# A change to a kernel

A Trainium2 kernel in raw Bass. Each change is traced through the code before it is run; then its result is given, and at the end why.

## The inputs

From the reference program:

~~~python
D_MODEL = 1024
BATCH = 1
SEQ = 1024
DEPTH = 1
CHUNK = 64
N_Q_HEADS = 8
N_KV_HEADS = 2
GQA_GROUP = N_Q_HEADS // N_KV_HEADS
HEAD_DIM = 64
ATT_WIDTH = N_Q_HEADS * HEAD_DIM
ATT_KV_WIDTH = N_KV_HEADS * HEAD_DIM
WINDOW = 128
BAND_CHUNKS = WINDOW // CHUNK
ROPE_THETA = 10000.0
DN_HEADS = 4
DN_HEAD_DIM = 128
DN_WIDTH = DN_HEADS * DN_HEAD_DIM
DN_QKV = 3 * DN_WIDTH
CONV_K = 4
D_FF = 4 * D_MODEL
N_BRANCHES = 2
IN_SPLITS = (ATT_WIDTH, ATT_KV_WIDTH, ATT_KV_WIDTH, DN_QKV, DN_HEADS, DN_HEADS, DN_WIDTH, N_BRANCHES * D_MODEL)
IN_COLS = int(sum(IN_SPLITS))
SPLIT_POINTS = tuple(int(v) for v in np.cumsum(IN_SPLITS)[:-1])
DEEPNORM_ALPHA = (2 * DEPTH) ** 0.25
DEEPNORM_BETA = (8 * DEPTH) ** -0.25
LN_EPS = 1e-5
RMS_EPS = 1e-6
kernel_name = "hybrid_swa_sink_gated_deltanet_deepnorm"
_drawn_inputs = setup_inputs
def setup_inputs(seed: int = 0) -> dict:
    key = jax.random.key(seed)
    ks = jax.random.split(key, 16)
    L = DEPTH
    nrm = jax.random.normal
    x = nrm(ks[0], (BATCH, SEQ, D_MODEL), jnp.float32)
    w_in = nrm(ks[1], (L, D_MODEL, IN_COLS), jnp.float32) * D_MODEL ** -0.5
    attn_sink = nrm(ks[2], (L, N_Q_HEADS), jnp.float32) * 0.5
    conv_w = nrm(ks[3], (L, CONV_K, DN_QKV), jnp.float32) * CONV_K ** -0.5
    a_log = jnp.log(jax.random.uniform(ks[4], (L, DN_HEADS), jnp.float32, minval=1.0, maxval=16.0))
    dt = jnp.exp(jax.random.uniform(ks[5], (L, DN_HEADS), jnp.float32, minval=math.log(1e-3), maxval=math.log(1e-1)))
    dt_bias = dt + jnp.log(-jnp.expm1(-dt))
    dn_norm_w = 1.0 + 0.1 * nrm(ks[6], (L, DN_HEAD_DIM), jnp.float32)
    w_branch_attn = nrm(ks[7], (L, ATT_WIDTH, D_MODEL), jnp.float32) * ATT_WIDTH ** -0.5
    w_branch_dn = nrm(ks[8], (L, DN_WIDTH, D_MODEL), jnp.float32) * DN_WIDTH ** -0.5
    w_out = nrm(ks[9], (L, D_MODEL, D_MODEL), jnp.float32) * (D_MODEL ** -0.5) * DEEPNORM_BETA
    ln1_g = 1.0 + 0.1 * nrm(ks[10], (L, D_MODEL), jnp.float32)
    ln1_b = 0.02 * nrm(ks[11], (L, D_MODEL), jnp.float32)
    w_up = nrm(ks[12], (L, D_MODEL, D_FF), jnp.float32) * D_MODEL ** -0.5
    w_down = nrm(ks[13], (L, D_FF, D_MODEL), jnp.float32) * (D_FF ** -0.5) * DEEPNORM_BETA
    ln2_g = 1.0 + 0.1 * nrm(ks[14], (L, D_MODEL), jnp.float32)
    ln2_b = 0.02 * nrm(ks[15], (L, D_MODEL), jnp.float32)
    return {'x': x, 'w_in': w_in, 'attn_sink': attn_sink, 'conv_w': conv_w, 'a_log': a_log, 'dt_bias': dt_bias, 'dn_norm_w': dn_norm_w, 'w_branch_attn': w_branch_attn, 'w_branch_dn': w_branch_dn, 'w_out': w_out, 'ln1_g': ln1_g, 'ln1_b': ln1_b, 'w_up': w_up, 'w_down': w_down, 'ln2_g': ln2_g, 'ln2_b': ln2_b}
def setup_inputs(seed=0):
    import zlib
    import numpy as np
    out = dict(_drawn_inputs(seed))
    spreads = {}
    factors = {'attn_sink': 8.0, 'a_log': 3.564, 'dn_norm_w': 3.307, 'ln1_b': 2.714, 'ln2_b': 2.878}
    for name, (base, spread) in spreads.items():
        noise = np.random.default_rng([zlib.crc32(name.encode()), seed]).standard_normal(out[name].shape)
        drawn = base * np.exp(spread * noise) if base else spread * noise
        out[name] = __import__('jax').numpy.asarray(drawn.astype(out[name].dtype))
    for name, factor in factors.items():
        out[name] = (out[name] * factor).astype(out[name].dtype)
    return out
~~~

## The kernel

This version passes the check below. Parts that the changes do not touch are left out, as marked.

~~~python
from contextlib import ExitStack
import numpy as np
import concourse.bass as bass
from concourse import mybir
F32 = mybir.dt.float32
F32R = mybir.dt.float32r
I32 = mybir.dt.int32
ALU = mybir.AluOpType
ACT = mybir.ActivationFunctionType
AX = mybir.AxisListType.X
P = 128
D = 1024
S = 1024
KT = D // P
NT = S // P
HALF = S // 2
CH = 64
HD = 64
NH = 4
FF = 4 * D
N_DN, N_DZ, N_Q, N_K, N_GATE = 12, 4, 4, 1, 16
# ... lines 22 to 24 left out
B_GATE = B_DZ + N_DZ
# ... lines 26 to 31 left out
NP = NF // 2
# ... lines 33 to 39 left out
PAD = CH
# ... lines 41 to 44 left out
SSCALE = float(HD) ** -0.5
BIG = 1e30
# ... lines 47 to 54 stand in the diff
UP_SLOT = [0, 1, 4, 5]
S_KB = [32, 36, 40, 44, 192, 196]
# ... lines 57 to 72 stand in the diff
    for q in range(4):
        cs[32 * q:32 * q + 32, 0, PAD:] = np.cos(ang).T
        cs[32 * q:32 * q + 32, 1, PAD:] = np.sin(ang).T * (1.0 if q % 2 else -1.0)
    mask = np.zeros((P, NT, 4), np.float32)
    mask[:, 0, 0] = -BIG
    return c, cs, mask
def hybrid_block(nc, A, out):
    with ExitStack() as ctx:
        base = 16512
        def at(name, kb, shape, dt=F32, extra=0):
            return nc.alloc_sbuf_tensor_at(name, shape, dt, offset=base + kb * KB + extra)
        def sem(name):
            return ctx.enter_context(nc.semaphore(name))
        park = nc.dram_tensor("park", [N_PARK, P, PAD + S], F32, kind="Internal").ap()
# ... lines 87 to 121 left out
        vn = workb("vn", 512, [P, NH, P])
        osb = workb("osb", 512, [P, NH, P])
        ys = workb("ys", 256, [P, NH, CH])
        o = [0]
        def worka(name, words, shape, dt=F32):
            r = at(name, 128, shape, dt, extra=o[0])
            o[0] += 4 * words
            assert o[0] <= 48 * KB
            return r
        rinv, vb, kq, att, kdec = [], [], [], [], []
        for p in range(2):
# ... lines 133 to 151 stand in the diff
        gtb = [at(f"gtb{q}", 84, [P, S], extra=8192 * q) for q in range(2)]
        mg = at("mg", 0, [P, NT, 2, KT, P], F32R)
# ... lines 154 to 158 left out
        wraw = [at(f"wraw{s_}", SLOT_KB[j] + 4, [P, KT, P]) for s_, j in enumerate(UP_SLOT)]
# ... lines 160 to 173 left out
        ring2h = [at(f"ring2h{s}", RING2_KB[s], [P, KT, P], F32R) for s in range(2)]
        ring2l = [at(f"ring2l{s}", RING2_KB[s] + 4, [P, KT, P], F32R) for s in range(2)]
# ... lines 176 to 182 stand in the diff
            r = at(name, 200, shape, dt, extra=o[0])
            o[0] += -(-4 * int(np.prod(shape[1:])) // 32) * 32
            assert o[0] <= 8056
            return r
        gs = [small(f"gs{p}", [P, NV]) for p in range(2)]
        convw = small("convw", [P, N_DN, 4])
        sink = small("sink", [P, NH])
# ... lines 190 to 207 left out
        lva, lrs, lnt, nmr = [at(name, 200, [P, NT], extra=5056 + 32 * i) for i, name in enumerate(("lva", "lrs", "lnt", "nmr"))]
        ps = [ctx.enter_context(nc.psum_tensor(f"ps{i}", [P, 512], F32)) for i in range(8)]
# ... lines 210 to 216 stand in the diff
            return ap.unsqueeze(1).to_broadcast([ap.shape[0], NH, ap.shape[1]])
        w_raw_in = [sem(f"w_raw_in{i}") for i in range(2)]
# ... lines 219 to 239 left out
        g_mm = sem("g_mm")
# ... lines 241 to 246 left out
        d_ok = sem("d_ok")
# ... lines 248 to 255 left out
        kt_ok = sem("kt_ok")
        tqn_mm = sem("tqn_mm")
        qt_ok = sem("qt_ok")
        eg_ok = sem("eg_ok")
        qegt_ok = sem("qegt_ok")
        kk_mm = sem("kk_mm")
        kq_mm = sem("kq_mm")
# ... lines 263 to 278 stand in the diff
        bt_in = sem("bt_in")
        bv_in = sem("bv_in")
# ... lines 281 to 349 left out
        waited = sem("waited")
# ... lines 351 to 360 left out
        def _(sp):
# ... lines 362 to 390 left out
            def load_v(t):
                if not (isinstance(t, int) and t == 0):
                    sp.wait_ge(pv_mm, 2 * t)
                for c in range(2):
                    sp.dma_start(vch[c][:, :], vpark[bass.ds(t * P + c * CH, P), :]).then_inc(bv_in, 16)
# ... lines 396 to 402 left out
            sp.dma_start(wavraw[:, :, :], A["wav"]).then_inc(wav_in, 16)
            for t in range(NT):
# ... lines 405 to 411 stand in the diff
            sp.dma_start(vpark[0:PAD, :], zero[0:PAD, :]).then_inc(pad_out, 16)
            sp.dma_start(park[B_K, :, 0:PAD], zero[:, 0:PAD]).then_inc(pad_out, 16)
# ... lines 414 to 478 left out
            def down_block(kind, i):
                f, half = 2 * i + (kind[1] == "2"), int(kind[2]) - 1
# ... lines 481 to 545 left out
        def _(pool):
            def split(m, rawslot, hi, lo, n=None):
# ... lines 548 to 553 left out
                for k in range(0, KT, 2):
                    ins = pool.tensor_tensor(lo[:, k:k + 2, :], src[:, k:k + 2, :], hi[:, k:k + 2, :].bitcast(F32), ALU.subtract)
# ... lines 556 to 561 left out
            def rope(t):
# ... lines 563 to 574 left out
                for e, r in enumerate((slice(0, CH), slice(CH, P))):
                    if e == 1:
                        pool.wait_ge(rope_low, t + 1)
                    for c in range(2):
                        ins = pool.tensor_tensor(qb[r, c, :, r], qraw[r, :, c * CH:(c + 1) * CH], qsw[r, :, c * CH:(c + 1) * CH], ALU.add)
# ... lines 580 to 616 left out
        def _(act):
            cp = lambda o_, i_: act.activation(o_, i_, ACT.Copy)
# ... lines 619 to 637 left out
            def store_dn(b, p):
                act.wait_ge(silu_ok, b + 1)
                dst = park[b, :, PAD:PAD + S] if isinstance(b, int) else park[bass.ds(b, 1), :, PAD:PAD + S].rearrange("a p s -> p (a s)")
# ... lines 641 to 660 left out
            def evac_half(b, h, bank, func, first=False):
# ... lines 662 to 664 left out
                act.activation(ub[h][:, :], ps[bank][:, :], func).then_inc(uni_out, 1)
                act.wait_ge(uni_out, 2 * b + (h + 1))
                dst = park[b, :, PAD + h * HALF:PAD + (h + 1) * HALF] if isinstance(b, int) else \
                    park[bass.ds(b, 1), :, PAD + h * HALF:PAD + (h + 1) * HALF].rearrange("a p s -> p (a s)")
                act.dma_start(dst, ub[h][:, :]).then_inc(ub_out[h], 16)
            for b in range(B_Q, B_DZ):
                for h in range(2):
                    evac_half(b, h, 2 * (b % 2) + h, ACT.Copy, first=(b == B_Q))
                if b == B_Q + 1:
# ... lines 674 to 678 left out
                    act.activation(gtmp[:, 2, :, :], gtmp[:, 2, :, :], ACT.Exp, scale=-1.0).then_inc(g_exp, 1)
# ... lines 680 to 682 left out
            act.activation(G[:, :, G_SDE:G_SDO + NH], G[:, :, G_SDE:G_SDO + NH], ACT.Exp).then_inc(g_dif, 1)
            for h in range(2):
                evac_half(B_DZ, h, 2 * (B_DZ % 2) + h, ACT.Silu)
            def a_scalars(t, p):
# ... lines 687 to 691 left out
                cp(gs[p][:, :], G[:, t, :] if isinstance(t, int) else G[:, bass.ds(t, 1), :].rearrange("p a v -> p (a v)")).then_inc(gs_ok, 1)
            def a_squares_q(t):
                act.wait_ge(trq_mm, t + 1)
                for h in range(NH):
                    act.activation(qn[:, h, :], C0h[:, h, :], ACT.Square, accum_out=ssa[:, h:h + 1])
            def a_squares_k(t):
                act.wait_ge(trk_mm, t + 1)
                for h in range(NH):
                    ins = act.activation(kn[:, h, :], C1h[:, h, :], ACT.Square, accum_out=ssa[:, NH + h:NH + h + 1])
# ... lines 701 to 729 stand in the diff
                    act.activation(pr[:, j, :], T0h[:, j, :], ACT.Exp, bias=nmx[:, j:j + 1], scale=SSCALE, accum_out=ssum[:, j:j + 1])
                act.activation(ses[:, :], sdf[:, :], ACT.Exp).then_inc(p_ok, 1)
            def b_pt(t, c):
                act.wait_ge(pt_mm, 2 * t + (c + 1))
                cp(prt[:, :, :], T0h).then_inc(pt_ok, 1)
            def b_ya(t, c):
                act.wait_ge(pv_mm, 2 * t + (c + 1))
                cp(y[:, 0:NH, bass.ds(t * P + c * CH, CH)], T0[:, 0:NH * CH].rearrange("p (j q) -> p j q", j=NH)).then_inc(ya_ok, 1)
            def b_vn(t, c):
                act.wait_ge(vn_mm, 2 * t + (c + 1))
                r = slice(c * CH, (c + 1) * CH)
                cp(vn[r, :, :], (C0h, C1h)[c][r]).then_inc(vn_ok, 1)
            def b_osq(t):
                act.wait_ge(o_mm, 2 * t + 2)
                for r, bank in ((slice(CH, P), O0h), (slice(0, CH), C0h)):
                    for h in range(NH):
                        ins = act.activation(osb[r, h, :], bank[r, h, :], ACT.Square, accum_out=ssb[r, h:h + 1])
                ins.then_inc(osq_ok, 1)
            def step(t, a, n, p, fill):
# ... lines 749 to 755 stand in the diff
                if t is not None: b_ya(t, 0)
                if a is not None: a_t1(a, p)
                if t is not None: b_osq(t)
# ... lines 759 to 781 stand in the diff
                evac_half(B_DZ + 1, h, h, ACT.Silu)
            def z_fill(i):
# ... lines 784 to 786 left out
            step(None, 0, 1, 0, z_fill)
            with act.Fori(0, NT // 2 - 1) as i:
                step(2 * i, 2 * i + 1, 2 * i + 2, 1, gate_fill(2 * i))
# ... lines 790 to 793 left out
            for h in range(2):
                for k in range(2 * NH):
# ... lines 796 to 801 left out
                    cp(yh[:, k, sl], y[:, k, sl]).then_inc(ysp_h, 1)
            for c in range(KT):
# ... lines 804 to 807 left out
                for h in range(2):
                    act.wait_ge(mg_a, 2 * c + h + 1)
                    cp(mg[:, 4 * h:4 * h + 4, 0, c, :], gta[q][:, h * HALF:(h + 1) * HALF].rearrange("p (t s) -> p t s", t=4)).then_inc(mg_h, 1)
            def norm(t):
                act.wait_ge(st_ok, t + 1)
                act.activation(acc[:, t, 1, :], acc[:, t, 0, :], ACT.Identity, bias=nmr[:, t:t + 1], scale=lrs[:, t:t + 1]).then_inc(nrm_ok, 1)
            def x1_hi(t):
                for n in range(2):
                    act.wait_ge(x1t_mm, 2 * t + n + 1)
                    cp(x1[:, t, 0, 4 * n:4 * n + 4, :], hv(ps[4 + 2 * (t % 2) + n])).then_inc(x1h_ok, 1)
# ... lines 818 to 893 left out
        def _(dve):
            done = {"n": 0, "base": 0}
            def chain(ins):
                ins.then_inc(chain_step, 1)
                done["n"] += 1
                dve.wait_ge(chain_step, done["base"] + done["n"])
# ... lines 900 to 923 left out
            def conv(b, p, first):
# ... lines 925 to 929 left out
                for k in range(1, 4):
                    ins = dve.scalar_tensor_tensor(out=cacc[p][:, :], in0=cb[p][:, k:k + S], scalar=w(k), in1=cacc[p][:, :], op0=ALU.mult, op1=ALU.add)
                    if k < 3:
                        chain(ins)
                    else:
                        ins.then_inc(conv_ok, 1)
# ... lines 936 to 953 left out
            tt(G[:, :, G_RAW:G_RAW + NH], gz, gtmp[:, 5, 0, :].unsqueeze(1).to_broadcast([P, NT, NH]), ALU.mult).then_inc(g_raw, 1)
            dve.wait_ge(g_mm, 3)
            tv = lambda bank, r=slice(0, P): bank[r, 0:NT * NH].rearrange("p (t h) -> p t h", t=NT)
            chain(dve.tensor_copy(G[:, :, G_CUM:G_CUM + NH], tv(T0)))
            chain(dve.tensor_copy(G[:, :, G_SDE:G_SDE + NH], tv(C0)))
            chain(dve.tensor_copy(G[:, :, G_SDO:G_SDO + NH], tv(C1)))
            chain(tt(G[0:CH, :, G_EGL:G_EGL + NH], G[0:CH, :, G_SDE:G_SDE + NH], G[0:CH, :, G_CUM:G_CUM + NH], ALU.subtract))
            tt(G[CH:P, :, G_EGL:G_EGL + NH], G[CH:P, :, G_SDO:G_SDO + NH], G[CH:P, :, G_CUM:G_CUM + NH], ALU.subtract).then_inc(g_eg, 1)
            dve.wait_ge(g_dif, 1)
            chain(tt(G[:, :, G_NBEG:G_NBEG + NH], G[:, :, G_BETA:G_BETA + NH], G[:, :, G_EG:G_EG + NH], ALU.mult))
            dve.tensor_scalar(G[:, :, G_NBEG:G_NBEG + NH], G[:, :, G_NBEG:G_NBEG + NH], -1.0, None, ALU.mult).then_inc(g_all, 1)
            dve.wait_ge(pad_out, 32)
# ... lines 966 to 978 stand in the diff
                newton(ssa[:, :], nwy[:, :], nwt[:, :])
                chain(dve.tensor_scalar(nwy[:, 0:NH], nwy[:, 0:NH], QSCALE, None, ALU.mult))
            def a_qn(t):
                tt(qn[:, :, :], C0h, bc(nwy[:, 0:NH], P), ALU.mult).then_inc(qn_ok, 1)
            def a_kn(t, p):
                chain(tt(kn[:, :, :], C1h, bc(nwy[:, NH:2 * NH], P), ALU.mult))
                tt(kdec[p][:, :, :], kn[:, :, :], bc(sc(p, G_EGL), P), ALU.mult).then_inc(kn_ok, 1)
            def a_vb(t, p):
                dve.wait_ge(trv_mm, t + 1)
                tt(vb[p][:, :, :], C0h, bc(sc(p, G_BETA), P), ALU.mult).then_inc(vb_ok, 1)
            def a_eargs(t, p):
# ... lines 990 to 1024 stand in the diff
                    chain(dve.tensor_scalar(T0h[:, :, 0:CH], T0h[:, :, 0:CH], gs[p][:, G_MASK:G_MASK + 1], None, ALU.add))
                chain(dve.tensor_reduce(smx[:, :], T0h, AX, ALU.max))
                chain(dve.scalar_tensor_tensor(out=mx[:, :], in0=smx[:, :], scalar=SSCALE, in1=sink[:, :], op0=ALU.mult, op1=ALU.max))
                chain(dve.tensor_scalar(nmx[:, :], mx[:, :], -1.0, None, ALU.mult))
                tt(sdf[:, :], sink[:, :], mx[:, :], ALU.subtract).then_inc(sm_ok, 1)
            def b_prob(t, c):
# ... lines 1031 to 1033 left out
                tt(pr[:, :, :], pr[:, :, :], bc(srd[:, :], P), ALU.mult).then_inc(pn_ok, 1)
            def b_x(t, c, p):
                dve.wait_ge(ks_mm, 2 * t + (c + 1))
                r = slice(c * CH, (c + 1) * CH)
                for h in range(NH):
                    ins = dve.scalar_tensor_tensor(out=xs[r, h, :], in0=(O0h, C0h)[c][r, h, :], scalar=gs[p][r, G_NBEG + h:G_NBEG + h + 1],
                                                   in1=vb[p][r, h, :], op0=ALU.mult, op1=ALU.add)
                ins.then_inc(x_ok, 1)
            def b_state(t, c, p):
                dve.wait_ge(ds_mm, 2 * t + (c + 1))
                g = G_SDE if c == 0 else G_SDO
                for h in range(NH):
                    ins = dve.scalar_tensor_tensor(out=st[:, h, :], in0=st[:, h, :], scalar=gs[p][:, g + h:g + h + 1],
                                                   in1=C1h[:, h, :], op0=ALU.mult, op1=ALU.add)
                ins.then_inc(s_ok, 1)
            def b_on(t):
# ... lines 1050 to 1053 left out
                tt(osb[0:CH, :, :], C0h[0:CH], bc(nwu[0:CH, :], P), ALU.mult).then_inc(on_ok, 1)
            def b_yd(t):
                dve.wait_ge(ont_mm, t + 1)
                dve.wait_ge(bs_in, 16 * t + 16)
                for c in range(2):
                    ins = dve.scalar_tensor_tensor(out=y[:, NH:2 * NH, bass.ds(t * P + c * CH, CH)], in0=O0h[:, :, (1 - c) * CH:(2 - c) * CH],
                                                   scalar=dnw[:, 0:1], in1=szt[:, :, c * CH:(c + 1) * CH], op0=ALU.mult, op1=ALU.mult)
                ins.then_inc(yd_ok, 1)
            def step(t, a, n, p, base):
                done["base"], done["n"] = base, 0
                if t is not None: b_x(t, 0, 1 - p)
                if t is not None: b_max(t, 0, 1 - p)
                if a is not None: a_eargs(a, p)
                if t is not None: b_state(t, 0, 1 - p)
                if t is not None: b_prob(t, 0)
                if t is not None: b_x(t, 1, 1 - p)
                if a is not None: a_m(a, p)
                if t is not None: b_state(t, 1, 1 - p)
                if t is not None: b_max(t, 1, 1 - p)
                if a is not None: a_ys(a, 1)
                if a is not None: a_r(a, 1, p)
                if n is not None: a_d(n, 1 - p)
                if t is not None: b_prob(t, 1)
                if t is not None: b_on(t)
                if a is not None: a_ys(a, 2)
                if a is not None: a_r(a, 2, p)
                if a is not None: a_ys(a, 3)
                if n is not None: a_norm(n)
                if a is not None: a_r(a, 3, p)
                if n is not None: a_qn(n)
                if a is not None: a_ys(a, 4)
                if t is not None: b_yd(t)
# ... lines 1086 to 1091 stand in the diff
            a_d(0, 0)
# ... lines 1093 to 1102 stand in the diff
            assert counts == (PER, PER), counts
            base = base1 + PER * (NT - 2)
            base += step(NT - 2, NT - 1, None, 1, base)
            base += step(NT - 1, None, None, 0, base)
            done["base"], done["n"] = base, 0
            for h in range(2):
                for k in range(2 * NH):
                    sl = slice(h * HALF, (h + 1) * HALF)
                    dve.wait_ge(ysp_h, 8 * h + k + 1)
                    tt(yl[:, k, sl], y[:, k, sl], yh[:, k, sl].bitcast(F32), ALU.subtract).then_inc(ysp_l, 1)
            for c in range(KT):
                q = c % 2
                dve.wait_ge(sg_ok, c + 1)
                for h in range(2):
# ... lines 1117 to 1120 left out
                    tt(gta[q][:, sl], gta[q][:, sl], gtb[q][:, sl], ALU.add).then_inc(mg_a, 1)
                    dve.wait_ge(mg_h, 2 * c + h + 1)
                    tt(mg[:, 4 * h:4 * h + 4, 1, c, :], gta[q][:, sl].rearrange("p (t s) -> p t s", t=4),
                       mg[:, 4 * h:4 * h + 4, 0, c, :].bitcast(F32), ALU.subtract).then_inc(mg_l, 1)
# ... lines 1125 to 1133 left out
            def combine(t):
                dve.wait_ge(x_in[t], 32)
                for n in range(2):
                    dve.wait_ge(oz_mm, 2 * t + n + 1)
                    bank = 2 * t + n if t < 4 else 2 * (t % 2) + n
                    ns = slice(n * 512, (n + 1) * 512)
                    dve.scalar_tensor_tensor(out=acc[:, t, 0, ns], in0=xres[t][:, ns], scalar=ALPHA, in1=ps[bank][:, :],
                                             op0=ALU.mult, op1=ALU.add).then_inc(z_ok, 1)
# ... lines 1142 to 1193 left out
            def t_add(kind, i):
                b = lambda k: down[k][i][:, :]
                dve.wait_ge(ta_ok, NP * (T_ADDS.index(kind) - 1) + i + 1) if kind != "T1" else None
                if kind == "T1":
                    ins = tt(b("B12"), b("B12"), b("B11"), ALU.add)
                elif kind == "T2":
                    ins = tt(b("B12"), b("B12"), b("B22"), ALU.add)
                elif kind == "T3":
                    ins = tt(b("B11"), b("B12"), b("B11"), ALU.subtract)
                else:
                    ins = tt(b("B12"), b("B12"), b("B21"), ALU.add)
# ... lines 1205 to 1231 left out
            FLUSH = [(0, 0, ALU.add, True), (1, 1, ALU.add, True), (0, 1, ALU.subtract, True), (0, 1, ALU.add, False),
                     (1, 1, ALU.subtract, False), (0, 0, ALU.add, False), (1, 0, ALU.add, True)]
            def flush(j, t):
                r, half, op, fresh = FLUSH[j]
                z, bank = quad(r, t, half), ps[4 * (1 - j % 2) + t][:, :]
# ... lines 1237 to 1247 left out
            def deviation2(a, b):
                for t in range(a, b):
                    ins = dve.bn_aggr(bmv[:, t, :], bst[:, t, :, :].rearrange("p a b -> p (a b)"))
# ... lines 1251 to 1291 left out
        def _(pe):
            mm = pe.matmul
# ... lines 1294 to 1322 left out
                project(2 * i + 1, 1, 2, 2)
            project(16, 0, 0, 2)
# ... lines 1325 to 1333 stand in the diff
                    self.blocks, self.pos, self.lag1 = blocks, 0, lag1
                def __call__(self, n):
                    for _ in range(n):
                        j, r = divmod(self.pos, 48)
                        if j >= len(self.blocks):
# ... lines 1339 to 1349 left out
                        ins = mm(ps[h][:, :], w, x_, start=(r == 0), stop=(r == 23))
                        if r == 23:
                            ins.then_inc(uni_mm, 1)
                        self.pos += 1
            def trans(bank, src):
                for h in range(NH):
                    last = pe.transpose(bank[:, h, :], src(h), ident)
                return last
            def a_grow(t, p):
# ... lines 1359 to 1361 left out
                trans(C1h, lambda h: gs[p][:, G_CUM + h:G_CUM + h + 1].to_broadcast([P, P])).then_inc(grow_mm, 1)
            def a_trq(t):
# ... lines 1364 to 1366 left out
                trans(C0h, lambda h: dnt[:, h, :]).then_inc(trq_mm, 1)
            def a_trk(t):
                pe.wait_ge(eg_ok, t + 1)
                trans(C1h, lambda h: dnt[:, NH + h, :]).then_inc(trk_mm, 1)
            def a_trv(t):
                pe.wait_ge(qn_ok, t + 1)
                trans(C0h, lambda h: dnt[:, 2 * NH + h, :]).then_inc(trv_mm, 1)
            def a_trn(t):
                if isinstance(t, int) and t == 0:
                    pe.wait_ge(uni_out, 2 * 18)
                else:
                    pe.wait_ge(a_done, t)
                pe.wait_ge(kn_ok, t + 1)
                trans(A1h, lambda h: kn[:, h, :]).then_inc(tkn_mm, 1)
                pe.wait_ge(qn_ok, t + 1)
                trans(A0h, lambda h: qn[:, h, :]).then_inc(tqn_mm, 1)
# ... lines 1383 to 1419 stand in the diff
                    pe.wait_ge(ya_ok, 2 * t + c)
                for j in range(NH):
                    last = mm(T0h[:, j, :], qb[:, c, j, :], kr[:, c * CH:c * CH + P], start=True, stop=True)
                last.then_inc(sc_mm, 1)
            def b_pt(t, c):
                pe.wait_ge(pn_ok, 2 * t + (c + 1))
                trans(T0h, lambda j: pr[:, j, :]).then_inc(pt_mm, 1)
# ... lines 1427 to 1433 left out
            def b_ks(t, c, p):
                if c == 0:
                    pe.wait_ge(qegt_ok, t + 1)
# ... lines 1437 to 1447 left out
            def b_vn(t, c, p):
                r = slice(c * CH, (c + 1) * CH)
                if c == 0:
                    pe.wait_ge(a_done, t + 1)
                pe.wait_ge(x_ok, 2 * t + (c + 1))
                pe.sem_inc(waited, 1)
                for h in range(NH):
                    last = mm((C0h, C1h)[c][r, h, :], rinv[p][r, h, :], xs[r, h, :], start=True, stop=True)
                last.then_inc(vn_mm, 1)
            def b_ds(t, c, p):
                r = slice(c * CH, (c + 1) * CH)
                other = slice((1 - c) * CH, (2 - c) * CH)
                pe.wait_ge(vn_ok, 2 * t + (c + 1))
                for h in range(NH):
# ... lines 1462 to 1468 stand in the diff
                trans(O0h, lambda h: osb[:, h, :]).then_inc(ont_mm, 1)
            def step(t, a, n, p, fill, f):
# ... lines 1471 to 1474 left out
                fill(f[0])
# ... lines 1476 to 1490 left out
                fill(f[5])
                if a is not None: a_y(a, 1, p)
                fill(f[6])
                if a is not None: a_u(a, 1, p)
                if n is not None: a_grow(n, q)
# ... lines 1496 to 1530 stand in the diff
            z1(4)
            a_trq(0)
# ... lines 1533 to 1538 left out
            step(None, 0, 1, 0, Fill([(19, 1), (20, 0)], lambda j: 1), full)
            gates = lambda t: Fill([(2 * t + B_GATE, 1), (2 * t + (B_GATE + 1), 0)], lambda j: 1)
            with pe.Fori(0, NT // 2 - 1) as i:
# ... lines 1542 to 1548 stand in the diff
                pe.wait_ge(w_ready, b + 1)
                for h in range(2):
                    sl = slice(h * HALF, (h + 1) * HALF)
# ... lines 1552 to 1576 left out
            def out_tile(t, inside=None):
                bank = 2 * (t % 2)
# ... lines 1579 to 1630 left out
            def product(n, t, first, final):
                outp = ps[4 * (1 - n // NP % 2) + t][:, :]
# ... lines 1633 to 1657 left out
def kernel(x, w_in, attn_sink, conv_w, a_log, dt_bias, dn_norm_w, w_branch_attn, w_branch_dn, w_out, ln1_g, ln1_b, w_up, w_down, ln2_g, ln2_b):
# ... lines 1659 to 1673 left out
    c, rope, mask = constants()
# ... lines 1675 to 1687 left out
    ins = {k: nc.dram_tensor("in_" + k, list(v.shape), mybir.dt.from_np(v.dtype), kind="ExternalInput").ap() for k, v in arrays.items()}
# ... lines 1689 to 1692 left out
~~~

## The check

Each version is built for the chip and then run in the instruction-level simulator with its race detector on. The run must end, and the outputs must be finite and agree with the reference within bounds. A version can fail by a data race, a semaphore race, a deadlock, NaN or inf, wrong values, a read of memory that it has not written, or a refusal by the build. The simulator fills memory that was never written with NaN and refuses most reads of bytes that still belong to an earlier tile. The race detector takes semaphore waits and drains, with what follows from them, as order. Queue order serves between TensorE's matmuls and transposes, except in the row-tile case below; on another engine it does not order a compute instruction's write after an earlier compute instruction's read, whatever the distance. It also counts as data races, when nothing orders them, two engines on one PSUM bank and 32-partition quadrant, reads included; two matmuls from different row tiles of one tiling mode into one bank and quadrant; and two Pool instructions in which different Q7 cores both read or both write the same 16 partitions, the cores being counted from each operand's start partition. A wait on an engine's compute instruction covers its earlier compute instructions. Most reads of SBUF or PSUM bytes last written under another tensor's name are refused, padding included.

## Change 1, to the kernel above

~~~diff
--- before.py
+++ after.py
@@ -47,8 +47,9 @@
 MAGIC = float(0x5F3759DF)
 G_RAW, G_CUM, G_BETA, G_NBEG, G_EG, G_EGL, G_SDE, G_SDO, G_MASK = 0, 4, 8, 12, 16, 20, 24, 28, 32
 NV = 36
-C_ID, C_UB, C_MU, C_ML, C_LV, C_ONE = 0, 1, 2, 3, 4, 10
-NC = 11
+M_MU, M_ML, M_ID, M_L0 = 0, 1, 2, 3
+NM = 9
+NCOL = 3 * P + NM * CH
 KB = 1024
 SLOT_KB = [160, 168, 64, 72, 184, 176, 80, 88]
 RING2_KB = [176, 184]
@@ -57,16 +58,15 @@
 def constants():
     i = np.arange(P)
     same = (i[:, None] // CH) == (i[None, :] // CH)
-    c = np.zeros((P, NC, P), np.float32)
-    c[:, C_ID] = np.eye(P)
-    c[:, C_UB] = same & (i[:, None] <= i[None, :])
-    c[:, C_MU] = np.where(same & (i[:, None] <= i[None, :]), 0.0, -BIG)
-    c[:, C_ML] = np.where(same & (i[:, None] > i[None, :]), 0.0, BIG)
-    for l in range(6):
-        b = 1 << l
-        r, q = i[:, None] // b, i[None, :] // b
-        c[:, C_LV + l] = same & (r % 2 == 1) & (q == r - 1)
-    c[:, C_ONE] = 1.0
+    r, q = i[:, None] % CH, np.arange(CH)[None, :]
+    m = np.zeros((P, NM, CH), np.float32)
+    m[:, M_MU] = np.where(r <= q, 0.0, -BIG)
+    m[:, M_ML] = np.where(r > q, 0.0, BIG)
+    m[:, M_ID] = r == q
+    m[:, M_L0] = (r % 2 == 1) & (q == r - 1)
+    for l in range(1, 6):
+        m[:, M_L0 + l] = ((q >> l) % 2 == 1) & ((r >> l) == (q >> l) - 1)
+    c = np.concatenate([np.eye(P), same & (i[:, None] <= i[None, :]), np.ones((P, P)), m.reshape(P, NM * CH)], 1).astype(np.float32)
     inv = (np.float32(10000.0) ** (-np.arange(0, HD, 2, dtype=np.float32) / np.float32(HD))).astype(np.float32)
     ang = (np.arange(S, dtype=np.float32)[:, None] * inv[None, :]).astype(np.float32)
     cs = np.zeros((P, 2, PAD + S), np.float32)
@@ -133,19 +133,15 @@
             rinv.append(worka(f"rinv{p}", 256, [P, NH, CH]))
             vb.append(worka(f"vb{p}", 512, [P, NH, P]))
             kq.append(worka(f"kq{p}", 1024, [P, NH, 4, CH]))
-            att.append(worka(f"att{p}", 512, [P, NH, P]))
+            att.append(worka(f"att{p}", 256, [P, NH, CH]))
             kdec.append(worka(f"kdec{p}", 512, [P, NH, P]))
-        kt = worka("kt", 512, [P, NH, P])
         dnt = worka("dnt", 1536, [P, 3 * NH, P])
-        dd = worka("dd", 512, [P, NH, P])
+        dd, eml, emu, em0 = [worka(name, 256, [P, NH, CH]) for name in ("dd", "eml", "emu", "em0")]
         kn = worka("kn", 512, [P, NH, P])
         qn = worka("qn", 512, [P, NH, P])
         qeg = worka("qeg", 512, [P, NH, P])
         qt = worka("qt", 512, [P, NH, P])
-        mm_ = worka("mm", 512, [P, NH, P])
-        ml = worka("ml", 512, [P, NH, P])
-        rb = worka("rb", 512, [P, NH, P])
-        tb = worka("tb", 512, [P, NH, P])
+        mm_, ml, *tb = [worka(name, 256, [P, NH, CH]) for name in ("mm", "ml", "tb0", "tb1")]
         yh = at("yh", 96, [P, 2 * NH, S], F32R)
         yl = at("yl", 128, [P, 2 * NH, S], F32R)
         gta = [at(f"gta{q}", 80, [P, S], extra=8192 * q) for q in range(2)]
@@ -176,7 +172,7 @@
         slh = [at(f"slh{s}", SLOT_KB[s], [P, KT, P], F32R) for s in range(8)]
         sll = [at(f"sll{s}", SLOT_KB[s] + 4, [P, KT, P], F32R) for s in range(8)]
         raw = [at(f"raw{s}", 192 + 4 * s, [P, KT * P]) for s in range(2)]
-        cst = at("cst", 200, [P, NC, P])
+        cst = at("cst", 200, [P, NCOL])
         G = at("G", 200, [P, NT, NV], extra=5632)
         o = [5632 + 4 * NT * NV]
         def small(name, shape, dt=F32):
@@ -210,7 +206,10 @@
         A0, A1, T0, C0, C1, O0 = ps[2:8]
         hv = lambda bank: bank[:, :].rearrange("p (h d) -> p h d", h=NH)
         A0h, A1h, T0h, C0h, C1h, O0h = map(hv, (A0, A1, T0, C0, C1, O0))
-        ident = cst[:, C_ID, :]
+        ident, upper, ones = [cst[:, i * P:(i + 1) * P] for i in range(3)]
+        msk = lambda i: cst[:, 3 * P + i * CH:3 * P + (i + 1) * CH]
+        half = lambda bank, i: bank[:, i * NH * CH:(i + 1) * NH * CH].rearrange("p (h c) -> p h c", h=NH)
+        chunks = (slice(0, CH), slice(CH, P))
         def bc(ap, n):
             return ap.unsqueeze(2).to_broadcast([ap.shape[0], ap.shape[1], n])
         def bh(ap):
@@ -263,16 +262,15 @@
         earg_ok = sem("earg_ok")
         e_ok = sem("e_ok")
         m_ok = sem("m_ok")
+        ee_ok = sem("ee_ok")
         at_ok = sem("at_ok")
         t1_ok = sem("t1_ok")
         t1_mm = sem("t1_mm")
         r0_ok = sem("r0_ok")
-        ml_ok = sem("ml_ok")
         y_mm = sem("y_mm")
         ys_ok = sem("ys_ok")
-        rb_ok = sem("rb_ok")
         u_mm = sem("u_mm")
-        rt_mm = sem("rt_mm")
+        ut_mm = sem("ut_mm")
         r_ok = sem("r_ok")
         tb_ok = sem("tb_ok")
         a_done = sem("a_done")
@@ -405,7 +403,7 @@
                 sp.dma_start(xraw[:, :, t * P:(t + 1) * P], A["xT"][:, :, t * P:(t + 1) * P]).then_inc(x_in[t], 16)
                 if t in (1, 3):
                     load_w(t // 2, t // 2)
-            for dst, name in ((cst[:, :, :], "cst"), (G[:, :, G_MASK:NV], "mask"), (convw[:, :, :], "convw"), (sink[:, :], "sink"),
+            for dst, name in ((cst[:, :], "cst"), (G[:, :, G_MASK:NV], "mask"), (convw[:, :, :], "convw"), (sink[:, :], "sink"),
                               (alog[:, :], "alog"), (dtb[:, :], "dtb"), (dnw[:, :], "dnw")):
                 sp.dma_start(dst, A[name]).then_inc(c_in, 16)
             sp.wait_ge(zero_ok, 1)
@@ -701,29 +699,19 @@
                 ins.then_inc(sq_ok, 1)
             def a_kt_qt(t, p):
                 act.wait_ge(tkn_mm, t + 1)
-                cp(kt[:, :, :], A1h)
+                cp(kq[p][:, :, 0:4:3, :], A1[:, :].rearrange("p (h c i) -> p h c i", h=NH, c=2))
                 act.wait_ge(tqn_mm, t + 1)
                 cp(qt[:, :, :], A0h).then_inc(qt_ok, 1)
-                cp(kq[p][:, :, 0, :], A1h[:, :, 0:CH])
-                cp(kq[p][:, :, 3, :], A1h[:, :, CH:P]).then_inc(kt_ok, 1)
             def a_eg(t):
                 act.wait_ge(d_ok, t + 1)
                 act.activation(qeg[:, :, :], C1h, ACT.Exp).then_inc(eg_ok, 1)
             def a_exps(t):
                 act.wait_ge(earg_ok, t + 1)
-                act.activation(qeg[:, :, :], qeg[:, :, :], ACT.Exp)
-                act.activation(qn[:, :, :], qn[:, :, :], ACT.Exp, scale=-1.0).then_inc(e_ok, 1)
+                act.activation(eml[:, :, :], eml[:, :, :], ACT.Exp, scale=-1.0)
+                act.activation(emu[:, :, :], emu[:, :, :], ACT.Exp).then_inc(e_ok, 1)
             def a_t1(t, p):
                 act.wait_ge(t1_mm, t + 1)
-                cp(rinv[p][0:CH, :, :], A0h[0:CH, :, 0:CH])
-                cp(rinv[p][CH:P, :, :], A0h[CH:P, :, CH:P]).then_inc(r0_ok, 1)
-            def a_rb(t, l, p):
-                act.wait_ge(r_ok, 4 * t + l)
-                cp(rb[0:CH, :, 0:CH], rinv[p][0:CH, :, :])
-                cp(rb[CH:P, :, CH:P], rinv[p][CH:P, :, :]).then_inc(rb_ok, 1)
-            def a_tb(t, l):
-                act.wait_ge(rt_mm, 4 * t + l)
-                cp(tb[:, :, :], A1h).then_inc(tb_ok, 1)
+                cp(rinv[p][:, :, :], half(A0, 1)).then_inc(r0_ok, 1)
             def b_exps(t, c):
                 act.wait_ge(sm_ok, 2 * t + (c + 1))
                 for j in range(NH):
@@ -749,7 +737,6 @@
                 if a is not None: a_kt_qt(a, p)
                 if t is not None: b_vn(t, 0)
                 if t is not None: b_exps(t, 0)
-                if a is not None: a_exps(a)
                 if t is not None: b_pt(t, 0)
                 if t is not None: b_vn(t, 1)
                 fill(0)
@@ -759,23 +746,17 @@
                 if t is not None: b_exps(t, 1)
                 if n is not None: a_scalars(n, 1 - p)
                 if n is not None: a_eg(n)
-                if a is not None: a_rb(a, 1, p)
-                if a is not None: a_tb(a, 1)
+                if n is not None: a_exps(n)
                 fill(1)
                 if t is not None: b_pt(t, 1)
                 if n is not None: a_squares_q(n)
-                if a is not None: a_rb(a, 2, p)
                 if n is not None: a_squares_k(n)
                 if t is not None: b_ya(t, 1)
-                if a is not None: a_tb(a, 2)
-                if a is not None: a_rb(a, 3, p)
                 fill(2)
-                if a is not None: a_tb(a, 3)
-                if a is not None: a_rb(a, 4, p)
-                if a is not None: a_tb(a, 4)
                 fill(3)
             a_scalars(0, 0)
             a_eg(0)
+            a_exps(0)
             a_squares_q(0)
             a_squares_k(0)
             for h in range(2):
@@ -966,13 +947,22 @@
             dve.wait_ge(vpark_out, 16)
             for q in range(2):
                 dve.wait_ge(dn_out[q], 8 * N_DN)
-            dve.memset(rb[:, :, :], 0.0)
             dve.memset(qb[:, :, :, :], 0.0).then_inc(init_ok, 1)
             dve.memset(st[:, :, :], 0.0).then_inc(s_ok, 1)
             sc = lambda p, g: gs[p][:, g:g + NH]
             def a_d(t, p):
                 dve.wait_ge(grow_mm, t + 1)
-                tt(dd[:, :, :], C1h, bc(sc(p, G_CUM), P), ALU.subtract).then_inc(d_ok, 1)
+                for r in chunks:
+                    ins = tt(dd[r, :, :], C1h[r, :, r], bc(gs[p][r, G_CUM:G_CUM + NH], CH), ALU.subtract)
+                ins.then_inc(d_ok, 1)
+                dve.wait_ge(d_ok, t + 1)
+                tt(eml[:, :, :], dd[:, :, :], bh(msk(M_ML)), ALU.add)
+                tt(emu[:, :, :], dd[:, :, :], bh(msk(M_MU)), ALU.add).then_inc(earg_ok, 1)
+            def a_ee(t, p):
+                dve.wait_ge(e_ok, t + 1)
+                tt(eml[:, :, :], eml[:, :, :], bc(sc(p, G_BETA), CH), ALU.mult).then_inc(ee_ok, 1)
+                dve.wait_ge(ee_ok, 2 * t + 1)
+                tt(em0[:, :, :], eml[:, :, :], bh(msk(M_L0)), ALU.mult).then_inc(ee_ok, 1)
             def a_norm(t):
                 dve.wait_ge(sq_ok, t + 1)
                 chain(dve.tensor_scalar(ssa[:, :], ssa[:, :], RMS_EPS, None, ALU.add))
@@ -990,35 +980,27 @@
                 dve.wait_ge(qt_ok, t + 1)
                 dve.wait_ge(eg_ok, t + 1)
                 tt(kq[p][:, :, 1:3, :].rearrange("p h a c -> p h (a c)"), qt[:, :, :], qeg[:, :, :], ALU.mult).then_inc(qegt_ok, 1)
-                dve.wait_ge(tqn_mm, t + 1)
-                tt(qn[:, :, :], dd[:, :, :], bh(cst[:, C_ML, :]), ALU.add)
-                dve.wait_ge(qegt_ok, t + 1)
-                tt(qeg[:, :, :], dd[:, :, :], bh(cst[:, C_MU, :]), ALU.add).then_inc(earg_ok, 1)
             def a_m(t, p):
-                dve.wait_ge(e_ok, t + 1)
                 dve.wait_ge(kk_mm, t + 1)
-                for h in range(NH):
-                    ins = dve.scalar_tensor_tensor(out=mm_[:, h, :], in0=A0h[:, h, :], scalar=gs[p][:, G_BETA + h:G_BETA + h + 1],
-                                                   in1=qn[:, h, :], op0=ALU.mult, op1=ALU.mult)
-                ins.then_inc(m_ok, 1)
+                dve.wait_ge(ee_ok, 2 * t + 2)
+                tt(ml[:, :, :], half(A0, 0), em0[:, :, :], ALU.mult).then_inc(m_ok, 1)
+                tt(mm_[:, :, :], half(A0, 0), eml[:, :, :], ALU.mult).then_inc(m_ok, 1)
+                dve.wait_ge(m_ok, 2 * t + 1)
+                tt(tb[0][:, :, :], bh(msk(M_ID)), ml[:, :, :], ALU.subtract).then_inc(t1_ok, 1)
                 dve.wait_ge(kq_mm, t + 1)
-                tt(att[p][:, :, :], A1h, qeg[:, :, :], ALU.mult).then_inc(at_ok, 1)
-                dve.wait_ge(m_ok, t + 1)
-                chain(tt(ml[:, :, :], mm_[:, :, :], bh(cst[:, C_LV, :]), ALU.mult))
-                tt(tb[:, :, :], bh(ident), ml[:, :, :], ALU.subtract).then_inc(t1_ok, 1)
-                dve.wait_ge(t1_ok, t + 1)
-                a_ml(t, 1)
-            def a_ml(t, l):
-                tt(ml[:, :, :], mm_[:, :, :], bh(cst[:, C_LV + l, :]), ALU.mult).then_inc(ml_ok, 1)
+                tt(att[p][:, :, :], half(A1, 0), emu[:, :, :], ALU.mult).then_inc(at_ok, 1)
             def a_ys(t, l):
                 dve.wait_ge(y_mm, 5 * t + l)
-                dve.tensor_copy(ys[:, :, :], A0[:, 0:NH * CH].rearrange("p (h c) -> p h c", h=NH)).then_inc(ys_ok, 1)
+                tt(ys[:, :, :], half(A0, 0), bh(msk(M_L0 + l)), ALU.mult).then_inc(ys_ok, 1)
+            def a_r(t, l, p):
                 if l < 5:
-                    a_ml(t, l + 1)
-            def a_r(t, l, p):
+                    dve.wait_ge(ut_mm, 4 * t + l)
+                    dve.wait_ge(t1_ok, t + 1)
+                    tt(tb[l % 2][:, :, :], tb[(l - 1) % 2][:, :, :], half(A0, 0), ALU.subtract).then_inc(tb_ok, 1)
                 dve.wait_ge(u_mm, 5 * t + l)
-                tt(rinv[p][:, :, :], rinv[p][:, :, :], A1[:, 0:NH * CH].rearrange("p (h c) -> p h c", h=NH), ALU.subtract).then_inc(
-                    r_ok if l < 5 else a_done, 1)
+                if l == 1:
+                    dve.wait_ge(r0_ok, t + 1)
+                tt(rinv[p][:, :, :], rinv[p][:, :, :], half(A1, 0), ALU.subtract).then_inc(r_ok if l < 5 else a_done, 1)
             def b_max(t, c, p):
                 dve.wait_ge(sc_mm, 2 * t + (c + 1))
                 if c == 0:
@@ -1086,6 +1068,7 @@
                 if a is not None: a_r(a, 4, p)
                 if n is not None: a_kn(n, 1 - p)
                 if a is not None: a_ys(a, 5)
+                if n is not None: a_ee(n, 1 - p)
                 if n is not None: a_vb(n, 1 - p)
                 if a is not None: a_r(a, 5, p)
                 return done["n"]
@@ -1093,10 +1076,11 @@
             a_norm(0)
             a_qn(0)
             a_kn(0, 0)
+            a_ee(0, 0)
             a_vb(0, 0)
             base0 = done["n"]
             base1 = base0 + step(None, 0, 1, 0, base0)
-            PER = 34
+            PER = 33
             with dve.Fori(0, NT // 2 - 1) as i:
                 counts = (step(2 * i, 2 * i + 1, 2 * i + 2, 1, 2 * PER * i + base1),
                           step(2 * i + 1, 2 * i + 2, 2 * i + 3, 0, 2 * PER * i + (base1 + PER)))
@@ -1325,9 +1309,9 @@
             pe.wait_ge(g_raw, 2)
             graw = G[:, :, G_RAW:G_RAW + NH]
             tv = lambda bank: bank[:, 0:NT * NH].rearrange("p (t h) -> p t h", t=NT)
-            mm(tv(T0), cst[:, C_UB, :], graw, start=True, stop=True).then_inc(g_mm, 1)
-            mm(tv(C0), cst[0:CH, C_ONE, :], G[0:CH, :, G_RAW:G_RAW + NH], start=True, stop=True).then_inc(g_mm, 1)
-            mm(tv(C1), cst[CH:P, C_ONE, :], G[CH:P, :, G_RAW:G_RAW + NH], start=True, stop=True).then_inc(g_mm, 1)
+            mm(tv(T0), upper, graw, start=True, stop=True).then_inc(g_mm, 1)
+            mm(tv(C0), ones[0:CH], G[0:CH, :, G_RAW:G_RAW + NH], start=True, stop=True).then_inc(g_mm, 1)
+            mm(tv(C1), ones[CH:P], G[CH:P, :, G_RAW:G_RAW + NH], start=True, stop=True).then_inc(g_mm, 1)
             project(17, 1, 2, 2)
             class Fill:
                 def __init__(self, blocks, lag1):
@@ -1383,37 +1367,47 @@
             def a_kk(t, p):
                 pe.wait_ge(qt_ok, t + 1)
                 for h in range(NH):
-                    last = mm(A0h[:, h, :], kt[:, h, :], kt[:, h, :], start=True, stop=True)
+                    for c, r in enumerate(chunks):
+                        last = mm(half(A0, 0)[r, h, :], kq[p][:, h, 3 * c, :], kq[p][:, h, 3 * c, :], start=True, stop=True)
                 last.then_inc(kk_mm, 1)
             def a_kq(t, p):
-                pe.wait_ge(kt_ok, t + 1)
+                pe.wait_ge(qt_ok, t + 1)
                 for h in range(NH):
-                    last = mm(A1h[:, h, :], kt[:, h, :], qt[:, h, :], start=True, stop=True)
+                    for c, r in enumerate(chunks):
+                        last = mm(half(A1, 0)[r, h, :], kq[p][:, h, 3 * c, :], qt[:, h, r], start=True, stop=True)
                 last.then_inc(kq_mm, 1)
             def a_t1(t):
                 pe.wait_ge(t1_ok, t + 1)
-                trans(A0h, lambda h: tb[:, h, :]).then_inc(t1_mm, 1)
+                pe.wait_ge(m_ok, 2 * t + 2)
+                pe.sem_inc(waited, 1)
+                for h in range(NH):
+                    for r in chunks:
+                        last = mm(half(A0, 1)[r, h, :], tb[0][r, h, :], ident[r, r], start=True, stop=True)
+                last.then_inc(t1_mm, 1)
+            def blocks(outp, lhs, rhs):
+                for h in range(NH):
+                    for r in chunks:
+                        last = mm(outp[r, h, :], lhs[r, h, :], rhs[r, h, :], start=True, stop=True)
+                return last
             def a_y(t, l, p):
-                pe.wait_ge(ml_ok, 5 * t + l)
                 if l == 1:
+                    pe.wait_ge(m_ok, 2 * t + 2)
                     pe.wait_ge(r0_ok, t + 1)
                 else:
+                    pe.wait_ge(tb_ok, 4 * t + (l - 1))
                     pe.wait_ge(r_ok, 4 * t + (l - 1))
-                for h in range(NH):
-                    last = mm(A0[:, h * CH:(h + 1) * CH], ml[:, h, :], rinv[p][:, h, :], start=True, stop=True)
-                last.then_inc(y_mm, 1)
+                pe.sem_inc(waited, 1)
+                blocks(half(A0, 0), mm_, rinv[p]).then_inc(y_mm, 1)
             def a_u(t, l, p):
                 pe.wait_ge(ys_ok, 5 * t + l)
                 if l == 1:
                     pe.wait_ge(at_ok, t + 1)
                 else:
                     pe.wait_ge(tb_ok, 4 * t + (l - 1))
-                for h in range(NH):
-                    last = mm(A1[:, h * CH:(h + 1) * CH], tb[:, h, :], ys[:, h, :], start=True, stop=True)
-                last.then_inc(u_mm, 1)
-            def a_tr(t, l):
-                pe.wait_ge(rb_ok, 4 * t + l)
-                trans(A1h, lambda h: rb[:, h, :]).then_inc(rt_mm, 1)
+                pe.sem_inc(waited, 1)
+                if l < 5:
+                    blocks(half(A0, 0), ys, tb[(l - 1) % 2]).then_inc(ut_mm, 1)
+                blocks(half(A1, 0), tb[(l - 1) % 2], ys).then_inc(u_mm, 1)
             def b_scores(t, c):
                 pe.wait_ge(rope_ok, t + 1)
                 if not (isinstance(t, int) and t == 0 and c == 0):
@@ -1462,7 +1456,7 @@
                     last = mm(C1h[:, h, :], kdec[p][r, h, :], vn[r, h, :], start=True, stop=True)
                 last.then_inc(ds_mm, 1)
                 for h in range(NH):
-                    last = mm((O0h, C0h)[c][other, h, :], att[p][r, h, r], vn[r, h, :], start=False, stop=(h == NH - 1), skip_group_check=True)
+                    last = mm((O0h, C0h)[c][other, h, :], att[p][r, h, :], vn[r, h, :], start=False, stop=(h == NH - 1), skip_group_check=True)
                 last.then_inc(o_mm, 1)
             def b_ont(t):
                 pe.wait_ge(on_ok, t + 1)
@@ -1496,35 +1490,27 @@
                 fill(f[7])
                 if a is not None: a_y(a, 2, p)
                 fill(f[8])
-                if a is not None: a_tr(a, 1)
-                fill(f[9])
                 if a is not None: a_u(a, 2, p)
                 if t is not None: b_pt(t, 1)
                 if n is not None: a_trq(n)
                 if n is not None: a_trk(n)
-                fill(f[10])
+                fill(f[9])
                 if a is not None: a_y(a, 3, p)
                 if t is not None: b_pv(t, 1)
-                fill(f[11])
-                if a is not None: a_tr(a, 2)
-                fill(f[12])
+                fill(f[10])
                 if a is not None: a_u(a, 3, p)
                 if t is not None: b_ont(t)
-                fill(f[13])
+                fill(f[11])
                 if a is not None: a_y(a, 4, p)
-                fill(f[14])
-                if a is not None: a_tr(a, 3)
-                fill(f[15])
+                fill(f[12])
                 if a is not None: a_u(a, 4, p)
                 if n is not None: a_trv(n)
-                fill(f[16])
+                fill(f[13])
                 if a is not None: a_y(a, 5, p)
-                fill(f[17])
-                if a is not None: a_tr(a, 4)
-                fill(f[18])
+                fill(f[14])
                 if a is not None: a_u(a, 5, p)
                 fill(96)
-            full = [6, 4, 8, 6, 4, 6, 5, 6, 6, 8, 4, 3, 4, 4, 4, 5, 5, 4, 4]
+            full = [5, 5, 8, 8, 6, 7, 6, 5, 6, 6, 5, 5, 6, 5, 5, 8]
             z1 = Fill([(18, 0)], lambda j: 2)
             z1(14)
             a_grow(0, 0)
@@ -1542,7 +1528,7 @@
                 step(2 * i, 2 * i + 1, 2 * i + 2, 1, gates(2 * i), full)
                 step(2 * i + 1, 2 * i + 2, 2 * i + 3, 0, gates(2 * i + 1), full)
             step(NT - 2, NT - 1, None, 1, gates(NT - 2), full)
-            step(NT - 1, None, None, 0, gates(NT - 1), [8, 10, 10, 10, 8, 10, 0, 6, 0, 0, 9, 0, 0, 9, 0, 0, 0, 0, 0])
+            step(NT - 1, None, None, 0, gates(NT - 1), [8, 10, 10, 10, 8, 10, 0, 6, 0, 9, 0, 9, 0, 0, 0])
             for c in range(KT):
                 b = B_BR + c
                 s, q = b % 2, c % 2
~~~

### Trace

1. The hunks, in order.
   - Constants: `cst` becomes `[P, NCOL]`, NCOL = 3·128 + 9·64 = 960, with masks folded to 64 columns.
   - Work tiles: `att`, `dd`, `mm_`, `ml` shrink to `[P, NH, CH]`. New tiles are `eml`, `emu`, `em0`, `tb0`, `tb1`; `kt` and `rb` go.
   - Views: `upper`, `ones`, `msk`, `half`, `chunks`.
   - Semaphores: `ee_ok` and `ut_mm` are added; `ml_ok`, `rb_ok` and `rt_mm` go; `kt_ok` loses its increment.
   - ACT: `a_kt_qt` writes `kq` directly, `a_exps` moves to n, `a_rb` and `a_tb` go.
   - DVE: `a_d`, `a_ee`, `a_m`, `a_ys`, `a_r`, PER 33.
   - PE: 64-wide blocks in `a_kk`, `a_kq`, `a_t1`, `a_y`, `a_u`; `att` index; fill lists.

2. Space. The worka list becomes 2·(256+512+1024+256+512) = 5120, plus 1536, 1024, 2048 and 1024, which is 10752 words or 43008 bytes against 49152. `cst` takes 3840 bytes, below `G` at 5632. Mask indices reach `M_L0 + 5` = 8, the last of nine.

3. Values. Is the folded inverse the same? `eml` = exp(cum_i − cum_q) below the diagonal, times beta. `emu` = exp(cum_q − cum_i) for r ≤ q. Elsewhere the argument is −1e30, which gives 0.
   `tb[0]` = I − M0 is the exact inverse for 2×2 blocks, and `a_t1` transposes it into `rinv` = U. `a_y` gives MᵀU. U is block diagonal, so masking the product with the upper block of level l equals masking M first. `a_u` gives U·M_lᵀ·U from `tb`.T @ `ys`, and the transposed update `ys`.T @ `tb` = T·M_l·T. Levels 1 to 5 cover block sizes 2 to 32. The algebra agrees.

4. `kq` slices `0:4:3` are rows 0 and 3, chunks 0 and 1 of the transposed keys. `a_kk` uses index 3c for output partitions `r`, with 128 contraction rows. `a_kq` pairs it with `qt[:, h, r]`, so `att[r, h, :]` in `b_ds` holds the old diagonal block.

5. Row tiles. `outp[r]`, `lhs[r]`, `rhs[r]`: chunk 0 is rows 0–63 into quadrants 0–1, chunk 1 is rows 64–127 into quadrants 2–3. No two row tiles meet in one bank and quadrant. The Trainium skill's tensor engine page says matmuls complete in program order, so the increment on the last block covers the others. The new tiled groups in `a_t1`, `a_y` and `a_u` each put `pe.sem_inc(waited, 1)` after their waits.

6. Bank A0 and A1 for one t. ACT reads A1 and A0, then `qt_ok`; PE `a_kk` and `a_kq` follow that wait.
   - DVE reads A0 twice (`m_ok` 2t+1, 2t+2), and PE `a_t1` waits 2t+2 before writing the upper half of the same bank. ACT copies it; PE `a_y(1)` waits `r0_ok`.
   - DVE `a_ys(1)` reads A0; PE `a_u(1)` waits `ys_ok` 5t+1 and `at_ok`, so both banks are free.
   - In `a_r(1)`, DVE reads A0 while PE may still write A1, a different bank. `a_y(2)` waits `tb_ok` 4t+1 and `r_ok` 4t+1.
   - Level 5 issues no `ut`: `ut_mm` ends at 4t+4, `tb_ok` at 4t+4, `u_mm` at 5t+5. For t=0 that is 4, 4, 5; for t=3, 16, 16, 20; for t=7, 32, 32, 40.
   - The next `a_trn` waits `a_done`. No overlap on either bank.

7. `tb` ping-pong. `a_r(l)` writes `tb[l % 2]`, which PE `a_u(l-1)` read. DVE waited `u_mm` for l−1. DVE's own read of it at l−1 is covered by `tb_ok`, PE `a_y(l)`, then `y_mm` in `a_ys(l)`. Level 1 reads `tb[0]` after `t1_ok`. Level 5 uses `tb[0]`, written at level 4. The next `a_m` rewrites `tb[0]` after `kk_mm`, which follows `a_u(5)`.
   `ys` is rewritten only after `u_mm`. `rinv` at level 1 has an added `r0_ok` wait; later levels go through `r_ok`, `a_y`, `y_mm`.

8. Single-buffered `eml` and `emu`. Could `a_d(n)` overwrite `emu` before `att` for a has read it? Queue order is not enough on DVE. `a_d(n)` follows `a_r(a, 1)`, which waits `u_mm`; PE `a_u(1)` waited `at_ok` a+1, after all `a_m` reads. Closed for `eml`, `em0` and `emu`. `dd`'s earlier reads close through `earg_ok`, ACT, `e_ok` in `a_ee`. ACT rewrites both after `earg_ok`, and DVE reads `emu` after the `e_ok` wait in `a_ee`. `em0` is awaited as `ee_ok` 2t+2.

9. Buffers that lost waits. `qeg`: ACT `a_eg(n)` overwrites what DVE `a_eargs(a)` read; `d_ok` n+1 comes from a later DVE instruction and covers it. `qn`: ACT `a_squares_q(n)` rewrites it after the `tqn_mm` wait of `a_kt_qt(a)`. `kn`: `tkn_mm` implies `kn_ok`, hence the `kdec` read. `kq[p]`: `tkn_mm` follows PE's earlier `b_ks` reads. C1: PE `a_trk` waits `eg_ok`, which waits `d_ok`, so the two sliced DVE reads are done. The removed `rb` memset has no reader left.

10. `kt_ok` now has no increment. The printed waiter, in `a_kq`, moves to `qt_ok`; whether a left-out line of `b_ks` waits on it cannot be seen. Its printed wait is `qegt_ok`, which implies `qt_ok` and so the `kq` copy.

11. Chain count. `a_m` loses one `chain`, and nothing else chained changes: 34 − 1 = 33 matches PER. Increments of the reused `d_ok`, `m_ok` and `ee_ok` each come from DVE alone, in order.

12. Deadlock over fills. ACT `fill(0)` precedes `a_t1`, so PE needs 24 steps before `a_y(1)`: 5+5+8+8+6+7 = 39. ACT `fill(1)` precedes `b_pt(t, 1)`; PE has done 62 before `b_pv(t, 1)`, against 48. In the last step, the sums are 56 and 71. PE's bank waits on this step's ACT fills start at 48, with `full` inside `f[7]`, after `a_grow(n)`, so ACT can reach `fill(0)`. Largest index is 14; the lists have 16 and 15 entries. `a_exps(n)` needs only `a_d(n)`, which `a_eg(n)` already needed. Prologue: ACT `a_exps(0)` comes before the squares, and DVE `a_ee(0)` waits `e_ok` 1. No cycle appears.

13. Legality. Each new DVE operation has at most one PSUM tensor input and FP32 output in SBUF. Matmul operands start at partitions 0 or 64. `half` is reassigned in printed code only inside nested functions.

14. The riskiest new access is `a_d(n)` writing the single-buffered `emu`, closed by `pe.wait_ge(at_ok, t + 1)` through `u_mm`. The remaining doubt is in left-out lines, `kt_ok` above all. The forecast is a pass.

Verdict before the run: it passes the check (chance of passing: 83 in 100).

### Result

The version passed the check. It also gave the right result on a Trainium2 chip.

## Why change 1 passed

A near version failed with a data race:

~~~text
PsumBankConflict: PSUM bank conflict (core 0): PE WRITE(ps2) and the earlier DVE READ(ps2) both use PSUM bank 2, partitions 0-31, and nothing orders them: the earlier instruction is DVE instruction #124 and engine PE is only synchronized with DVE instructions through #123.
Prior Instruction I-3213 : DVE TensorTensor out=[dt.float32@mm_102_set:[[256, 128], [1, 256]]] in=[dt.float32@ps2_set:[[512, 128], [1, 256]], dt.float32@eml_95_set:[[256, 128], [1, 256]]] op=AluOpType.mult  update:S[m_ok]++1
[cut]
~~~

From that version to this one (the hunks that bear on the fault; 5 others are left out):

~~~diff
--- before.py
+++ after.py
@@ -984,7 +984,8 @@
                 dve.wait_ge(kk_mm, t + 1)
                 dve.wait_ge(ee_ok, 2 * t + 2)
-                chain(tt(ml[:, :, :], half(A0, 0), em0[:, :, :], ALU.mult))
-                tt(tb[:, :, :], bh(msk(M_ID)), ml[:, :, :], ALU.subtract).then_inc(t1_ok, 1)
+                tt(ml[:, :, :], half(A0, 0), em0[:, :, :], ALU.mult).then_inc(m_ok, 1)
                 tt(mm_[:, :, :], half(A0, 0), eml[:, :, :], ALU.mult).then_inc(m_ok, 1)
+                dve.wait_ge(m_ok, 2 * t + 1)
+                tt(tb[0][:, :, :], bh(msk(M_ID)), ml[:, :, :], ALU.subtract).then_inc(t1_ok, 1)
                 dve.wait_ge(kq_mm, t + 1)
                 tt(att[p][:, :, :], half(A1, 0), emu[:, :, :], ALU.mult).then_inc(at_ok, 1)
@@ -1378,8 +1379,9 @@
             def a_t1(t):
                 pe.wait_ge(t1_ok, t + 1)
+                pe.wait_ge(m_ok, 2 * t + 2)
                 pe.sem_inc(waited, 1)
                 for h in range(NH):
                     for r in chunks:
-                        last = mm(half(A0, 1)[r, h, :], tb[r, h, :], ident[r, r], start=True, stop=True)
+                        last = mm(half(A0, 1)[r, h, :], tb[0][r, h, :], ident[r, r], start=True, stop=True)
                 last.then_inc(t1_mm, 1)
             def blocks(outp, lhs, rhs):
~~~

The tightest new spot is bank A0 in `a_m`. DVE reads `half(A0, 0)` twice, for `ml` and for `mm_`, and PE `a_t1` then writes `half(A0, 1)`: other columns, but the same bank and quadrants.

The near version issued `ml`, then `tb` with `t1_ok`, then the `mm_` read with `m_ok`, and its `a_t1` waited only for `t1_ok`. The message names that `mm` read as DVE #124, with PE synchronized through #123. #123 is likely the `t1_ok` instruction, and the unprinted PE write is likely `a_t1`, since it is the next PE write to A0 and waited only for `t1_ok`; the near version's `a_y` is not printed, but it reads `mm_` and so needs `m_ok`.

Here `mm_` is issued before `tb`, so `t1_ok` already covers it, and `pe.wait_ge(m_ok, 2 * t + 2)` names both reads. Either closes the pair. The kernel before the change was safe the same way: `dve.wait_ge(m_ok, t + 1)` stood before `ml` and `t1_ok`.

The deciding rule is that two engines on one PSUM bank and 32-partition quadrant need an order, reads and disjoint columns included. The check and the message state it, and the Trainium skill's PSUM page reports such overlaps as a hardware error. The near version on a chip: not run.

The trace in hindsight. The forecast was right. Step 6 decided it: it pairs both A0 reads (`m_ok` 2t+1 and 2t+2) with `a_t1`'s wait for 2t+2, the pair that the near version left open. It does not add that `t1_ok` now covers the `mm_` read too. Step 14 ranks `emu` as riskiest; its closure there holds.

One wording is false. Step 11: "reused `d_ok`, `m_ok` and `ee_ok`"; `ee_ok` is new in this change, as step 1 says. Its single-engine, in-order finding stands.

Recounted and right: 10752 words, 43008 bytes, 960 columns, PER 33, fills 39, 62, 56 and 71.

Steps 9 (`b_ks` reads), 10 (`kt_ok`) and 12 (the Fill body) rested on left-out lines. The pass settles that no unseen `kt_ok` wait or fill order hangs.

To carry over. When a change packs a new matmul output into the unused half of a PSUM bank, or reorders the reads of that bank, check that waits or drains, directly or through other engines, order the matmul after the other engine's last read of the bank in the same quadrants, whichever columns are read; a wait on that read or on a later compute instruction of that engine does.
